# A change to a kernel

A Trainium2 kernel in raw Bass. Each change is traced through the code before it is run; then its result is given, and at the end why.

## The inputs

From the reference program:

~~~python
D_MODEL = 1024
BATCH = 1
SEQ = 512
DEPTH = 2
N_BRANCH = 4
BRANCH_WIDTH = 512
CONV_TAPS = 3
SC_WIDTH = BRANCH_WIDTH
NSA_HEADS = 8
NSA_KV_GROUPS = 2
NSA_HPG = NSA_HEADS // NSA_KV_GROUPS
NSA_HEAD_DIM = BRANCH_WIDTH // NSA_HEADS
CMP_BLOCK = 32
CMP_STRIDE = 16
SEL_BLOCK = 64
SEL_TOP_N = 16
SEL_Q_CHUNK = 32
WINDOW = 512
WIN_Q_BLOCK = 128
ROPE_THETA = 500000.0
ROPE_DIM = NSA_HEAD_DIM // 4
FORCE_SCORE = 1.0e4
RET_HEADS = 4
RET_HEAD_DIM = BRANCH_WIDTH // RET_HEADS
RET_CHUNK = 128
RET_THETA = 10000.0
POOL_WINDOWS = (2, 4, 8, 16)
POOL_GROUPS = 4
POOL_GROUP_DIM = BRANCH_WIDTH // POOL_GROUPS
D_FF = 2816
EPS = 1e-6
NEG_INF = -1e30
IN_SPLITS = (3 * SC_WIDTH, NSA_HEADS * NSA_HEAD_DIM, 3 * 2 * NSA_KV_GROUPS * NSA_HEAD_DIM, 3 * NSA_HEADS, 4 * BRANCH_WIDTH, BRANCH_WIDTH, N_BRANCH * D_MODEL)
D_IN = sum(IN_SPLITS)
kernel_name = 'hybrid_gated_parallel_mixer'
_drawn_inputs = setup_inputs
def setup_inputs(seed: int = 0) -> dict:
    key = jax.random.key(seed)
    ks = jax.random.split(key, 21)
    f32 = jnp.float32
    Dh = NSA_HEAD_DIM
    def nrm(k, shape, scale):
        return jax.random.normal(k, shape, f32) * scale
    def gain(k, shape):
        return 1.0 + 0.02 * jax.random.normal(k, shape, f32)
    return {
        'x': nrm(ks[0], (BATCH, SEQ, D_MODEL), 1.0),
        'norm1_g': gain(ks[1], (DEPTH, D_MODEL)),
        'w_in': nrm(ks[2], (DEPTH, D_MODEL, D_IN), D_MODEL ** -0.5),
        'b_gate': nrm(ks[3], (DEPTH, N_BRANCH * D_MODEL), 0.02),
        'sc_conv': nrm(ks[4], (DEPTH, CONV_TAPS, SC_WIDTH), CONV_TAPS ** -0.5),
        'cmp_pe': nrm(ks[5], (DEPTH, CMP_BLOCK, Dh), 0.1),
        'cmp_w1_k': nrm(ks[6], (DEPTH, CMP_BLOCK, Dh, Dh), (CMP_BLOCK * Dh) ** -0.5),
        'cmp_w2_k': nrm(ks[7], (DEPTH, Dh, Dh), Dh ** -0.5),
        'cmp_w1_v': nrm(ks[8], (DEPTH, CMP_BLOCK, Dh, Dh), (CMP_BLOCK * Dh) ** -0.5),
        'cmp_w2_v': nrm(ks[9], (DEPTH, Dh, Dh), Dh ** -0.5),
        'ret_gn_g': gain(ks[10], (DEPTH, BRANCH_WIDTH)),
        'pool_w': nrm(ks[11], (DEPTH, POOL_GROUPS, POOL_GROUP_DIM, POOL_GROUP_DIM), POOL_GROUP_DIM ** -0.5),
        'pool_scale': gain(ks[12], (DEPTH, BRANCH_WIDTH)),
        'w_branch': nrm(ks[13], (DEPTH, N_BRANCH, BRANCH_WIDTH, D_MODEL), BRANCH_WIDTH ** -0.5),
        'w_o': nrm(ks[14], (DEPTH, D_MODEL, D_MODEL), D_MODEL ** -0.5),
        'norm2_g': gain(ks[15], (DEPTH, D_MODEL)),
        'w_up': nrm(ks[16], (DEPTH, D_MODEL, 2 * D_FF), D_MODEL ** -0.5),
        'ffn_conv': nrm(ks[17], (DEPTH, CONV_TAPS, D_FF), CONV_TAPS ** -0.5),
        'w_down': nrm(ks[18], (DEPTH, D_FF, D_MODEL), D_FF ** -0.5),
        'final_norm_g': gain(ks[19], (D_MODEL,)),
    }
def setup_inputs(seed=0):
    import zlib
    import numpy as np
    out = dict(_drawn_inputs(seed))
    spreads = {}
    factors = {'b_gate': 7.152,
     'ret_gn_g': 7.104,
     'pool_scale': 4.795,
     'norm2_g': 2.95,
     'final_norm_g': 8.054,
     'cmp_pe': 5.866,
     'cmp_w1_k': 3.63,
     'cmp_w2_k': 3.745}
    for name, (base, spread) in spreads.items():
        noise = np.random.default_rng([zlib.crc32(name.encode()), seed]).standard_normal(out[name].shape)
        drawn = base * np.exp(spread * noise) if base else spread * noise
        out[name] = jnp.asarray(drawn.astype(out[name].dtype))
    for name, factor in factors.items():
        out[name] = (out[name] * factor).astype(out[name].dtype)
    return out
~~~

## The kernel

This version passes the check below. Parts that the changes do not touch are left out, as marked.

~~~python
from contextlib import ExitStack
import numpy as np
import concourse.bass as bass
from concourse import mybir
F32 = mybir.dt.float32
F32R = mybir.dt.float32r
ALU = mybir.AluOpType
ACT = mybir.ActivationFunctionType
AX = mybir.AxisListType
P = 128
S = 512
D = 1024
DC = D // P
LAYERS = 2
BW = 512
BC = BW // P
FF = 2816
FC = FF // P
HEADS, KV_GROUPS, DH = 8, 2, 64
BLOCK, STRIDE = 32, 16
NCMP = (S - BLOCK) // STRIDE + 1
RH, RD = 4, 128
POOLS = (2, 4, 8, 16)
EPS = 1e-6
NEG = -1e30
QT = S // P
CH = 8
RING = 3
A_GROUPS = 12
B_GROUPS = 32
J_GROUPS = 6
J0 = A_GROUPS + B_GROUPS
O0 = J0 + DC * J_GROUPS
U0 = O0 + DC
D0 = U0 + 2 * FC
DG = 3
GROUPS = D0 + DC * DG
assert GROUPS % RING == 0 and J_GROUPS % RING == 0
TJ0 = J0
TO0 = TJ0 + DC * 8
TU0 = TO0 + DC
TD0 = TU0 + 2 * FC
TILES = TD0 + DC
assert TILES % 2 == 0
A_TILES = ["k_cmp", "v_cmp", "k_slc", "k_win", "v_slc", "v_win", "q0", "q1", "q2", "q3", "gate", "pad"]
RET0 = [0, 16, 20, 24]
SC0 = [4, 7, 10, 29]
RET_SLOT = [70, 80, 96, 112]
POOL0 = [28, 13, 14, 15]
POOL_SLOT = [127, 83, 99, 115]
B_TILES = [None] * B_GROUPS
for _h in range(RH):
    B_TILES[RET0[_h]:RET0[_h] + 4] = [("rq", _h), ("rk", _h), ("rv", _h), ("rg", _h)]
for _j in range(BC):
    B_TILES[SC0[_j]:SC0[_j] + 3] = [("c", _j), ("h", _j), ("b", _j)]
    B_TILES[POOL0[_j]] = ("u", _j)
UNITS = 2 * QT * HEADS
SLOTS = 4 * B_GROUPS
SIDE = [[] for _ in range(SLOTS)]
UNIT_SLOT = 4
for _n in range(UNITS + 4):
    _e, _qi = SIDE[UNIT_SLOT + _n], _n // 16
    if _n < UNITS and _n % 16 == 0:
        _e.append(("cmp_scores", _qi))
    if _n < UNITS and _n % 16 == 2:
        _e.append(("cmp_scale", _qi))
    if _n < UNITS and _n % 16 == 4:
        _e.append(("cmp_turn", _qi))
    if _n % 2 == 0 and _n < UNITS:
        _e += [("scores", _n), ("scores", _n + 1)]
    if _n % 2 and _n < UNITS:
        _e.append(("scale", _n - 1))
    if _n % 2 and _n >= 5:
        _e.append(("values", _n - 5))
    if _n % 2 and 3 <= _n < UNITS + 2:
        _e += [("turn", _n - 3), ("turn", _n - 2)]
for _h in range(RH):
    _n0 = RET_SLOT[_h]
    SIDE[4 * (RET0[_h] + 3) + 3].append(("ret_turn", _h))
    for _m in range(QT):
        SIDE[_n0 + _m].append(("ret_scores", _h, _m))
        SIDE[_n0 + _m + 1].append(("ret_values", _h, _m))
    SIDE[_n0 + 5].append(("ret_gate", _h))
    SIDE[_n0 + 6].append(("ret_var", _h))
    SIDE[_n0 + (8 if _h < RH - 1 else 12)].append(("ret_end", _h))
    SIDE[POOL_SLOT[_h]].append(("pool", _h))
SIDE[2].append(("gate",))
for _b in range(B_GROUPS - 1):
    for _k in range(4):
        if B_TILES[_b][0] == "b":
            SIDE[4 * (_b + 1) + _k].append(("conv", B_TILES[_b][1], _k))
        if B_TILES[_b][0] == "u":
            SIDE[4 * (_b + 1) + _k].append(("mean", B_TILES[_b][1], _k))
        if B_TILES[_b][0] in ("rq", "rk") and _k < 2:
            SIDE[4 * (_b + 2) + 1 + _k].append(("rotate", B_TILES[_b], _k))
SEQUENCE = [_e for _slot in SIDE for _e in _slot]
S_USES = ["sumsq1", "hid_k", "hid_v", "kc", "vc", "kc_swap"]
S_USES += [_e for _e in SEQUENCE if _e[0] in ("gate", "cmp_scores", "scores", "ret_scores", "ret_var", "pool")]
S_USES += ["sumsq2"]
T_USES = ["v_slc", "v_win"]
for _e in SEQUENCE:
    if _e[0] in ("turn", "ret_turn"):
        T_USES.append(_e)
    if _e[0] == "cmp_turn":
        T_USES += [(*_e, 0), (*_e, 1)]
assert len(S_USES) % 2 == 0 and len(T_USES) % 2 == 0
V_MADE = ["win_k", "win_v", "k0", "k1", "arg_k", "hid_k", "q0", "arg_v", "q1", "hid_v", "q2", "q3", "kc"]
A_MADE = ["hid_k", "hid_v", "gate"]
for _slot in SIDE:
    for _e in _slot:
        if _e[0] in ("cmp_scores", "scores", "ret_gate", "ret_var") or _e[0] == "ret_values" and _e[2] == QT - 1:
            A_MADE.append(_e)
        if _e[0] == "scale":
            A_MADE += [_e, ("scale", _e[1] + 1)]
        if _e[0] in ("cmp_scores", "cmp_scale", "scale"):
            V_MADE.append(_e)
        if _e[0] == "mean" and _e[2] == 3:
            V_MADE.append(("u", _e[1]))
        if _e[0] == "rotate" and _e[2] == 1:
            V_MADE.append(_e[1])
V_MADE.append("branches")
PV = UNITS + RH * QT
OUTS = QT + RH
def _columns(parts):
    at, out = 0, {}
    for name, n in parts:
        out[name] = at
        at += n
    return out, at
VEC, NVEC = _columns([("norm1", DC), ("norm2", DC), ("b_gate", 4 * DC), ("sc_conv", 3 * BC), ("ret_gn", BC),
                      ("pool_scale", BC), ("ffn_conv", 3 * FC), ("pe", BLOCK), ("w2k", P), ("w2v", P)])
CON, NCON = _columns([("ident", P), ("swap", P), ("ones", P), ("causal", S), ("cmp_mask", QT * NCMP), ("seen", 1),
                      ("eps", 1), ("cos_a", S), ("sin_a", S), ("cos_c", NCMP), ("sin_c", NCMP), ("cos_r", S),
                      ("sin_r", S), ("pool_fix", 16 * 4)])
def build(nc, xT, weights, vec, w1, pool_w, consts, decay, out):
    with ExitStack() as ctx:
        sem = lambda name: ctx.enter_context(nc.semaphore(name))
        KB = 1024
        base = (nc.sbuf_base + 127) // 128 * 128
        def at(name, shape, dt, offset):
            n = 4 * int(np.prod(shape[1:]))
            assert base + offset + n <= nc.sbuf_usable_end, (name, offset)
            return nc.alloc_sbuf_tensor_at(name, shape, dt, offset=base + offset)
        x = at("x", [P, DC, S], F32, 0)
        xg_hi = at("xg_hi", [P, DC, S], F32R, 16 * KB)
        xg_lo = at("xg_lo", [P, DC, S], F32R, 32 * KB)
        w_raw = at("w_raw", [P, RING, CH * P], F32, 48 * KB)
        w_hi = at("w_hi", [P, RING, CH * P], F32R, 60 * KB)
        w_lo = at("w_lo", [P, RING, CH * P], F32R, 72 * KB)
        Y = 84 * KB
        y_hi = [at(f"y_hi{n}", [P, BC, S], F32R, Y + n * 16 * KB) for n in range(4)]
        y_lo = [at(f"y_lo{n}", [P, BC, S], F32R, Y + n * 16 * KB + 8 * KB) for n in range(4)]
        qT = at("qT", [P, 4, S], F32, Y + 48 * KB)
        kT = at("kT", [P, 2, S], F32, Y + 56 * KB)
        v_nat = at("v_nat", [P, 2, QT, P], F32, Y + 60 * KB)
# ... lines 156 to 162 left out
        W = Y + 64 * KB
# ... lines 164 to 182 left out
        R = W + 32 * KB
# ... lines 184 to 208 left out
        def C(name, n, rows=P):
            return con[0:rows, CON[name]:CON[name] + n]
        def V(name, i=0, n=1):
            return vc_[:, VEC[name] + i:VEC[name] + i + n]
        ident, swap, ones = C("ident", P), C("swap", P), C("ones", P)
        bank = lambda name: ctx.enter_context(nc.psum_tensor(name, [P, S], F32))
# ... lines 215 to 222 left out
        acc_free = sem("acc_free")
        s_done, s_free = sem("s_done"), sem("s_free")
        t_done, t_free = sem("t_done"), sem("t_free")
        pv_done, o_free = sem("pv_done"), sem("o_free")
        con_ready = sem("con_ready")
        vec_ready = sem("vec_ready")
        w1_ready = [sem("w1k_ready"), sem("w1v_ready")]
        x_in = [sem(f"x_in{c}") for c in range(DC)]
        pool_w_ready = sem("pool_w_ready")
        dec_ready = [sem("dec_ready0"), sem("dec_ready1")]
        rot_ready = [sem("rot_ready0"), sem("rot_ready1")]
        v_made = sem("v_made")
        a_made = sem("a_made")
        xg_ready = sem("xg_ready")
        ssq_ready = sem("ssq_ready")
        sq_ready = sem("sq_ready")
        root_ready = sem("root_ready")
        ssq_zero = sem("ssq_zero")
        tanh_ready = sem("tanh_ready")
        mrg_ready = sem("mrg_ready")
        conv_ready = sem("conv_ready")
        silu_ready = sem("silu_ready")
        act_ready = sem("act_ready")
        y_ready = sem("y_ready")
        stored = sem("stored")
        rows_done = sem("rows_done")
        passed = sem("passed")
        chain = sem("chain")
        chain_j, chain_f, chain_d = sem("chain_j"), sem("chain_f"), sem("chain_d")
        def s_use(L, name):
            return L * len(S_USES) + S_USES.index(name) + 1
        def t_use(L, name):
            return L * len(T_USES) + T_USES.index(name) + 1
        def v_count(L, name):
            return L * len(V_MADE) + V_MADE.index(name) + 1
        def a_count(L, name):
            return L * len(A_MADE) + A_MADE.index(name) + 1
        def s_of(name):
            return s_bank[S_USES.index(name) % 2]
        def t_of(name):
            return t_bank[T_USES.index(name) % 2]
        ROT = {n: i for i, n in enumerate(["k0", "k1", "q0", "q1", "q2", "q3"])}
        for h in range(RH):
            ROT[("rq", h)], ROT[("rk", h)] = 6 + 2 * h, 7 + 2 * h
        ROT_DMA = 16 * (3 * 4 + RH * 2)
        def rot_value(L, name):
            i = ROT[name] // 2
            return L * ROT_DMA + 16 * (4 * (i + 1) if i < 3 else 12 + 2 * (i - 2))
        A_AT = {"k0": 2, "k1": 3, "q0": 6, "q1": 7, "q2": 8, "q3": 9}
        def alone(engine):
            engine.sem_inc(passed, 1)
        def unit(u):
            return u // 16, u // 2 % 2, u % 16 // 4 + 4 * (u % 2)
        def pr_of(u):
            return (pr, pr_odd)[u // 2 % 2][:, u % 2, 0:(unit(u)[0] + 1) * P]
        block = ctx.enter_context(nc.Block())
        @block.sync
        def _(sp):
            def load_group(g, slot):
                sp.dma_start(w_raw[:, slot, :],
                             weights[bass.ds(g, 1), :, :].rearrange("a p n -> (a p) n")).then_inc(raw_ready[slot], 16)
            def load_groups(L, first, last):
                with sp.Fori(0, (last - first) // RING) as t:
                    for k in range(RING):
                        g = L * GROUPS + t * RING + (first + k)
                        sp.wait_ge(lo_ready, 1 + g - (RING - 1))
                        load_group(g + 0, (first + k) % RING)
            load_group(0, 0)
            sp.dma_start(vc_[:, :], vec[0, :, :]).then_inc(vec_ready, 16)
            sp.dma_start(x[:, 0, :], xT[:, 0, :]).then_inc(x_in[0], 16)
            for c in range(1, DC):
# ... lines 294 to 316 left out
        def _(pool):
            pool.sem_inc(lo_ready, 1)
            with pool.Fori(0, LAYERS * GROUPS // RING) as t:
                for k in range(RING):
                    pool.wait_ge(hi_ready, t * RING + (k + 1))
                    nc.gpsimd.tensor_tensor(w_lo[:, k, :], w_raw[:, k, :], w_hi[:, k, :].bitcast(F32),
                                            ALU.subtract).then_inc(lo_ready, 1)
        @block.scalar
        def _(act):
            def ahead(L, g, loop=None, per=0):
                at_g = L * (2 * GROUPS) + 2 * g
                turns = L * (16 * GROUPS // RING) + 16 * ((g + 2) // RING + 1)
                if loop is not None:
                    at_g = at_g + loop * (2 * per)
                    turns = turns + loop * (16 * per // RING)
                slot = (g + 2) % RING
                act.wait_ge(halves, 1 + at_g)
                act.wait_ge(raw_ready[slot], turns)
                nc.scalar.activation(w_hi[:, slot, :], w_raw[:, slot, :], ACT.Copy).then_inc(hi_ready, 1)
            def root(use, L):
                act.wait_ge(s_done, s_use(L, use))
                act.wait_ge(con_ready, 16)
                nc.scalar.activation(rstd[:, :], s_of(use)[:, :], ACT.Sqrt, bias=C("eps", 1),
                                     scale=1.0 / D).then_inc(root_ready, 1)
            def rotate_partners(L, name):
                i = ROT[name]
                dst = rot[:, i % 2, :]
                if isinstance(name, str):
                    act.wait_ge(acc_free, 1 + L * TILES + (A_AT[name] + 2))
                    if i >= 2:
                        before = [n for n, k in ROT.items() if k == i - 2][0]
                        act.wait_ge(v_made, v_count(L, before))
                    src = kT[:, int(name[1]), :] if name[0] == "k" else qT[:, int(name[1]), :]
                    for g in range(KV_GROUPS):
                        o = 64 * g
                        act.dma_start(dst[o:o + 8, :], src[o + 8:o + 16, :]).then_inc(rot_ready[i % 2], 16)
                        act.dma_start(dst[o + 8:o + 16, :], src[o:o + 8, :]).then_inc(rot_ready[i % 2], 16)
                else:
                    act.wait_ge(acc_free, 1 + L * TILES + (A_GROUPS + B_TILES.index(name) + 2))
                    before = [n for n, k in ROT.items() if k == i - 2][0]
                    act.wait_ge(v_made, v_count(L, before))
                    src = (rq if name[0] == "rq" else rk)[:, name[1] % 2, :]
                    act.dma_start(dst[0:64, :], src[64:128, :]).then_inc(rot_ready[i % 2], 16)
                    act.dma_start(dst[64:128, :], src[0:64, :]).then_inc(rot_ready[i % 2], 16)
# ... lines 361 to 366 left out
            with act.Fori(0, LAYERS) as L:
                for g in range(A_GROUPS):
# ... lines 369 to 374 left out
                    if g in (5, 8):
                        kind = "k" if g == 5 else "v"
                        act.wait_ge(v_made, v_count(L, f"arg_{kind}"))
                        nc.scalar.activation(hid_a, hid_a, ACT.Tanh, scale=0.7978845608028654).then_inc(a_made, 1)
# ... lines 379 to 381 left out
                for b in range(B_GROUPS):
                    ahead(L, A_GROUPS + b)
                    if 0 < b and B_TILES[b - 1][0] in ("rq", "rk"):
                        rotate_partners(L, B_TILES[b - 1])
                    for h in range(RH):
                        if b == 14 + 4 * h:
                            if h >= 2:
                                act.wait_ge(s_free, 1 + s_use(L, ("ret_scores", h - 2, QT - 1)) + 1)
                            act.dma_start(dec[:, h % 2, :], decay[h, :, :]).then_inc(dec_ready[h % 2], 16)
                    if b == 15:
# ... lines 392 to 394 left out
                    for n in range(4 * b, 4 * b + 4):
                        for e in SIDE[n]:
# ... lines 397 to 400 left out
                            elif e[0] == "scores":
                                u = e[1]
                                act.wait_ge(s_free, 1 + s_use(L, e) + 1)
                                nc.scalar.activation(pr_of(u), pr_of(u), ACT.Exp, bias=nmax[:, u % 2:u % 2 + 1], scale=-1.0,
                                                     accum_out=den[:, u % 4:u % 4 + 1]).then_inc(a_made, 1)
# ... lines 406 to 409 left out
                            elif e[0] == "ret_gate":
                                act.wait_ge(acc_free, 1 + L * TILES + (A_GROUPS + B_TILES.index(("rg", e[1])) + 2))
                                nc.scalar.activation(rg_t[:, :], rg[:, :], ACT.Tanh, scale=0.5).then_inc(a_made, 1)
                            elif e[0] == "ret_values" and e[2] == QT - 1:
                                act.wait_ge(o_free, 1 + L * OUTS + (QT + e[1] + 2))
                                nc.scalar.activation(pT[:, 1, :], pT[:, 0, :], ACT.Square).then_inc(a_made, 1)
                            elif e[0] == "ret_var":
# ... lines 417 to 434 left out
                def up(i, g, loop=None):
                    for k in range(2):
                        if loop is None:
                            ahead(L, g + k)
                        else:
                            ahead(L, g + k, loop, 2 * 3)
                        if i is None and k == 0:
# ... lines 442 to 445 left out
                        if k == 1:
                            act.wait_ge(conv_ready, L * FC + (1 if i is None else i + 1))
                            nc.scalar.activation(work[:, 2, :], work[:, 1, :], ACT.Tanh, scale=0.5).then_inc(silu_ready, 1)
                up(None, U0)
                with act.Fori(0, (FC - 1) // 3) as t:
                    for k in range(3):
                        up(t * 3 + (k + 1), U0 + 2 + 2 * k, t)
                with act.Fori(0, DC // 2) as t:
                    for k in range(2):
                        for m in range(DG):
                            ahead(L, D0 + DG * k + m, t, 2 * DG)
                        act.wait_ge(acc_free, 1 + L * TILES + t * 2 + (TD0 + k + 2))
                        act.wait_ge(con_ready, 16)
                        nc.scalar.activation(work[:, 2 + k, :], x[:, bass.ds(t * 2 + k, 1), :], ACT.Square).then_inc(sq_ready, 1)
            act.wait_ge(s_done, LAYERS * len(S_USES) + 1)
            nc.scalar.activation(rstd[:, :], s_bank[0][:, :], ACT.Sqrt, bias=C("eps", 1),
                                 scale=1.0 / D).then_inc(root_ready, 1)
        @block.vector
        def _(dve):
            ve = nc.vector
            made = {"s": 0, "t": 0, "v": 0}
            class Chain:
                def __init__(self, s):
                    self.s, self.base, self.n = s, 0, 0
                def __call__(self, ins):
                    self.n += 1
                    ins.then_inc(self.s, 1)
                    dve.wait_ge(self.s, self.base + self.n)
                def turn(self, base, n):
                    self.base, self.n, self.per = base, 0, n
                def end(self):
                    assert self.n == self.per, (self.s, self.n)
            then = Chain(chain)
            def split_x(c, gain, x_c, hi, lo):
                then_ = current[0]
                then_(ve.tensor_scalar(hi, x_c, gain, None, ALU.mult))
                ve.scalar_tensor_tensor(out=lo, in0=x_c, scalar=gain, in1=hi.bitcast(F32),
                                        op0=ALU.mult, op1=ALU.subtract).then_inc(xg_ready, 1)
            current = [then]
            for s in (acc_free, s_free, t_free, o_free, pv_done):
                dve.sem_inc(s, 2)
            for s in (mrg_ready, act_ready):
                dve.sem_inc(s, 1)
            then(ve.memset(small[:, :], 0.0))
            dve.wait_ge(vec_ready, 16)
            for c in range(DC):
                dve.wait_ge(x_in[c], 16)
                split_x(c, V("norm1", c), x[:, c, :], xg_hi[:, c, :], xg_lo[:, c, :])
            for c in range(DC):
                dve.wait_ge(sq_ready, c + 1)
                if c == 0:
                    ve.tensor_copy(ssq[:, :], first_sq[:, 0, :]).then_inc(ssq_ready, 1)
                else:
                    dve.wait_ge(ssq_ready, c)
                    ve.tensor_tensor(ssq[:, :], ssq[:, :], first_sq[:, c, :], ALU.add).then_inc(ssq_ready, 1)
            CHAIN0 = then.n
            SSQ0 = DC
            with dve.Fori(0, LAYERS) as L:
                then.turn(CHAIN0 + L * CHAIN_LAYER, CHAIN_LAYER)
                current[0] = then
                def take(T, out, in1=None, op=ALU.mult, count=None):
                    dve.wait_ge(halves, 1 + L * (2 * GROUPS) + 2 * (T + 1))
                    ve.tensor_tensor(out, acc[T % 2][0:out.shape[0], :], rstd[0:out.shape[0], :], op).then_inc(acc_free, 1)
                    dve.wait_ge(acc_free, 1 + L * TILES + (T + 2))
                def s_wait(name):
                    dve.wait_ge(s_done, s_use(L, name))
                def s_end(ins, name, wait=False):
                    made["s"] += 1
                    assert S_USES.index(name) + 1 == made["s"], name
                    ins.then_inc(s_free, 1)
                    if wait:
                        dve.wait_ge(s_free, 1 + s_use(L, name) + 1)
                def t_wait(name):
                    dve.wait_ge(t_done, t_use(L, name))
                def t_end(ins, name):
                    made["t"] += 1
                    assert T_USES.index(name) + 1 == made["t"], name
                    ins.then_inc(t_free, 1)
                def v_end(ins, name, wait=False):
                    made["v"] += 1
                    assert V_MADE.index(name) + 1 == made["v"], name
                    ins.then_inc(v_made, 1)
                    if wait:
                        dve.wait_ge(v_made, v_count(L, name))
                def inverse_root(use, n):
                    dve.wait_ge(root_ready, 2 * L + (n + 1))
                    ins = ve.reciprocal(rstd[:, :], rstd[:, :])
                    s_end(ins, use, wait=True)
                def rotate(name, z, cos, sin, parts=(0, 1)):
                    i = ROT[name]
                    r = rot[:, i % 2, :]
                    if 0 in parts:
                        dve.wait_ge(rot_ready[i % 2], rot_value(L, name))
                        ve.tensor_tensor(r, r, C(sin, S), ALU.mult).then_inc(chain, 1)
                        then.n += 1
                        then(ve.tensor_tensor(z, z, C(cos, S), ALU.mult))
                    if 1 in parts:
                        v_end(ve.tensor_tensor(z, z, r, ALU.add), name)
                def rotate_ret(e):
                    kind, h = e[1]
                    rotate(e[1], (rq if kind == "rq" else rk)[:, h % 2, :], "cos_r", "sin_r", (e[2],))
                def windows(src, dst, name):
                    view = src.rearrange("p (m r) -> p r m", r=STRIDE)
                    for a in range(2):
                        pe_ = V("pe", a * STRIDE, STRIDE).unsqueeze(2).to_broadcast([P, STRIDE, NCMP])
                        ins = ve.tensor_tensor(dst[:, a * STRIDE:(a + 1) * STRIDE, :], view[:, :, a:a + NCMP], pe_, ALU.add)
                        if a == 0:
                            ins.then_inc(chain, 1)
                            then.n += 1
                    v_end(ins, name)
                def gelu_arg(kind):
                    s_wait(f"hid_{kind}")
                    s_end(ve.tensor_copy(hid, s_of(f"hid_{kind}")[:, 0:NCMP]), f"hid_{kind}", wait=True)
                    then(ve.tensor_tensor(hid_a, hid, hid, ALU.mult))
                    then(ve.tensor_scalar(hid_a, hid_a, 0.044715, 1.0, ALU.mult, ALU.add))
                    v_end(ve.tensor_tensor(hid_a, hid_a, hid, ALU.mult), f"arg_{kind}")
                def gelu(kind):
                    dve.wait_ge(a_made, a_count(L, f"hid_{kind}"))
                    v_end(ve.scalar_tensor_tensor(out=hid, in0=hid_a, scalar=1.0, in1=hid,
                                                  op0=ALU.add, op1=ALU.mult), f"hid_{kind}")
# ... lines 566 to 612 left out
                def gate(e):
                    s_wait(e)
                    s_end(ve.tensor_scalar(gates[:, :, :], s_of(e)[:, :].rearrange("p (k n) -> p k n", k=QT)[:, :, 0:3 * HEADS],
                                           1.0, 0.5, ALU.add, ALU.mult), e, wait=True)
                def gate_over_sum(qi, branch, sums):
                    then(ve.reciprocal(scale8, sums))
                    g3 = gates[:, qi, :].rearrange("p (h b) -> p b h", b=3)[:, branch, :]
                    then(ve.tensor_tensor(scale8, scale8, g3, ALU.mult))
                def cmp_scores(e):
                    qi = e[1]
                    s_wait(e)
                    src = s_of(e)[:, 0:HEADS * 32].rearrange("p (h n) -> p h n", h=HEADS)[:, :, 0:NCMP]
                    m = C("cmp_mask", QT * NCMP).rearrange("p (q n) -> p q n", q=QT)[:, qi, :]
                    s_end(ve.tensor_tensor(cmp_p[:, :, :], src, m.unsqueeze(1).to_broadcast([P, HEADS, NCMP]), ALU.add), e, wait=True)
                    then(ve.tensor_reduce(c_max, cmp_p[:, :, :], AX.X, ALU.max))
                    v_end(ve.tensor_tensor(cmp_p[:, :, :], cmp_p[:, :, :], c_max.unsqueeze(2).to_broadcast([P, HEADS, NCMP]),
                                           ALU.subtract), e)
                def cmp_scale(e):
                    qi = e[1]
                    dve.wait_ge(a_made, a_count(L, ("cmp_scores", qi)))
                    then(ve.tensor_reduce(c_den, cmp_p[:, :, :], AX.X, ALU.add))
                    gate_over_sum(qi, 0, c_den)
                    if qi == 0:
                        then(ve.tensor_scalar(scale8, scale8, C("seen", 1), None, ALU.mult))
                    v_end(ve.tensor_tensor(cmp_p[:, :, :], cmp_p[:, :, :], scale8.unsqueeze(2).to_broadcast([P, HEADS, NCMP]),
                                           ALU.mult), e)
                def scores(e):
                    u = e[1]
                    w = (unit(u)[0] + 1) * P
                    s_wait(e)
                    alone(dve)
                    s_end(ve.tensor_tensor_reduce(pr_of(u), s_of(e)[:, 0:w], C("causal", S)[:, S - w:S],
                                                  -(DH ** -0.5), 3e38, ALU.add, ALU.min, nmax[:, u % 2:u % 2 + 1]), e)
                def scale(e):
                    u = e[1]
                    qi, br, j = unit(u)
                    sums, out_ = den[:, u % 4:u % 4 + 2], scl[:, u % 4:u % 4 + 2]
                    dve.wait_ge(a_made, a_count(L, ("scores", u + 1)))
                    then(ve.reciprocal(out_, sums))
                    g2 = gates[:, qi, :].rearrange("p (g h b) -> p b h g", g=2, b=3)[:, 1 + br, j, :]
                    v_end(ve.tensor_tensor(out_, out_, g2, ALU.mult), e)
                def turn(e):
                    u = e[1]
                    w = (unit(u)[0] + 1) * P
                    t_wait(e)
                    dve.wait_ge(pv_done, 1 + L * PV + u)
                    t_end(ve.tensor_copy(pT[:, u % 2, 0:w], t_of(e)[:, 0:w]), e)
                def values(e):
                    u = e[1]
                    if u % 16 != 14:
                        return
                    qi = unit(u)[0]
                    dve.wait_ge(pv_done, 1 + L * PV + (u + 3))
                    src = o_bank[qi % 2][:, :].rearrange("p (j n) -> p j n", j=BC)
                    hi, lo = (y[1][:, :, qi * P:(qi + 1) * P] for y in (y_hi, y_lo))
                    then(ve.tensor_copy(hi, src))
                    ve.tensor_tensor(lo, src, hi.bitcast(F32), ALU.subtract).then_inc(o_free, 1)
                def cmp_turn(e):
                    for half in range(2):
                        t_wait((*e, half))
                        dve.wait_ge(pv_done, 1 + L * PV + (16 * e[1] + 1))
                        t_end(ve.tensor_copy(cmp_pT[0:NCMP, half, :], t_of((*e, half))[0:NCMP, :]), (*e, half))
                def ret_scores(e):
                    h, m = e[1], e[2]
                    w = S - m * P
                    s_wait(e)
                    if m == 0:
                        dve.wait_ge(dec_ready[h % 2], L * 32 + 16 * (h // 2 + 1))
                    r = QT * h + m
                    dve.wait_ge(pv_done, 1 + L * PV + (UNITS + r))
                    s_end(ve.tensor_tensor(pr[:, m % 2, 0:w], s_of(e)[:, 0:w], dec[:, h % 2, 0:w], ALU.mult), e)
                def ret_values(e):
                    h, m = e[1], e[2]
                    if m < QT - 1:
                        return
                    dve.wait_ge(pv_done, 1 + L * PV + (UNITS + QT * h + QT + 1))
                    ve.tensor_copy(pT[:, 0, :], o_bank[h % 2][:, :]).then_inc(o_free, 1)
                    dve.wait_ge(o_free, 1 + L * OUTS + (QT + h + 2))
                def ret_turn(e):
                    t_wait(e)
                    src = t_of(e)[:, :].rearrange("p (k n) -> p k n", k=QT)
                    then(ve.tensor_reduce(v_sum, src, AX.X, ALU.add))
                    t_end(ve.scalar_tensor_tensor(out=rv[:, :, :], in0=v_sum.unsqueeze(2).to_broadcast([P, QT, RD]),
                                                  scalar=-1.0 / RD, in1=src, op0=ALU.mult, op1=ALU.add), e)
                def ret_gate(e):
                    dve.wait_ge(a_made, a_count(L, e))
                    then(ve.scalar_tensor_tensor(out=rg[:, :], in0=rg_t[:, :], scalar=1.0, in1=rg[:, :],
                                                 op0=ALU.add, op1=ALU.mult))
                def ret_var(e):
                    dve.wait_ge(a_made, a_count(L, e))
                    s_end(ve.reciprocal(pT[:, 1, :], pT[:, 1, :]), e, wait=True)
                def split_y(n, j, src):
                    hi, lo = y_hi[n][:, j, :], y_lo[n][:, j, :]
                    then(ve.tensor_copy(hi, src))
                    then(ve.tensor_tensor(lo, src, hi.bitcast(F32), ALU.subtract))
                def ret_end(e):
                    h = e[1]
                    o = pT[:, 0, :]
                    then(ve.scalar_tensor_tensor(out=o, in0=o, scalar=V("ret_gn", h), in1=pT[:, 1, :],
                                                 op0=ALU.mult, op1=ALU.mult))
                    then(ve.scalar_tensor_tensor(out=o, in0=o, scalar=0.5, in1=rg[:, :], op0=ALU.mult, op1=ALU.mult))
                    split_y(2, h, o)
                def pool(e):
                    g = e[1]
                    s_wait(e)
                    sc_ = V("pool_scale", g)
                    hi, lo = y_hi[3][:, g, :], y_lo[3][:, g, :]
                    then(ve.tensor_scalar(hi, s_of(e)[:, :], sc_, None, ALU.mult))
                    s_end(ve.scalar_tensor_tensor(out=lo, in0=s_of(e)[:, :], scalar=sc_, in1=hi.bitcast(F32),
                                                  op0=ALU.mult, op1=ALU.subtract), e)
                def conv(e):
# ... lines 724 to 733 left out
                    elif part == 2:
                        then(ve.tensor_copy(hi, y))
                    else:
                        then(ve.tensor_tensor(lo, y, hi.bitcast(F32), ALU.subtract))
                def mean(e):
                    g, part = e[1], e[2]
                    u, n = sc[:, 0, :], POOLS[g]
                    buf = lambda k: u if k == 0 else sc[:, 1 + k % 2, :]
                    if part <= g:
                        src, dst, k = buf(part), buf(part + 1), 1 << part
                        then(ve.tensor_copy(dst[:, 0:k], src[:, 0:k]))
                        then(ve.tensor_tensor(dst[:, k:S], src[:, k:S], src[:, 0:S - k], ALU.add))
                    if part == 3:
# ... lines 747 to 749 left out
                        v_end(ve.scalar_tensor_tensor(out=pooled[g], in0=src, scalar=1.0 / n, in1=u, op0=ALU.mult, op1=ALU.subtract),
                              ("u", g), wait=True)
                steps = {"gate": gate, "cmp_scores": cmp_scores, "scores": scores, "turn": turn, "values": values,
                         "cmp_turn": cmp_turn, "cmp_scale": cmp_scale, "scale": scale, "ret_scores": ret_scores,
                         "ret_values": ret_values, "ret_turn": ret_turn, "ret_gate": ret_gate, "ret_var": ret_var,
                         "ret_end": ret_end, "pool": pool, "conv": conv, "mean": mean, "rotate": rotate_ret}
                for b in range(B_GROUPS):
# ... lines 757 to 760 left out
                    T = A_GROUPS + b
# ... lines 762 to 790 left out
                def add_square(buf, value, c):
                    dve.wait_ge(sq_ready, value)
                    dve.wait_ge(ssq_ready, value - 1)
                    ve.tensor_tensor(ssq[:, :], ssq[:, :], work[:, buf, :], ALU.add).then_inc(ssq_ready, 1)
                dve.wait_ge(v_made, v_count(L, "branches"))
                for j in range(DC):
                    T = TO0 + j
# ... lines 798 to 805 left out
                def up(i, T_gate, cf, halves_gate, acc_gate):
                    u, c, t, v = (work[:, k, :] for k in range(4))
                    tap = lambda k: (V("ffn_conv", 3 * i + k) if isinstance(i, int)
                                     else vc_[:, bass.ds(i * 3 + (VEC["ffn_conv"] + k), 1)])
                    dve.wait_ge(act_ready, 1 + L * FC + i)
                    dve.wait_ge(halves, 1 + halves_gate)
# ... lines 812 to 823 left out
                    if isinstance(i, int):
                        hi, lo, t3 = act_hi[:, i, :], act_lo[:, i, :], t
                    else:
                        hi, lo, t3 = act_hi[:, bass.ds(i, 1), :], act_lo[:, bass.ds(i, 1), :], work[:, 2:3, :]
                    alone(dve)
                    cf(ve.tensor_copy(hi, t3))
                    ve.tensor_tensor(lo, t3, hi.bitcast(F32), ALU.subtract).then_inc(act_ready, 1)
                inverse_root("sumsq2", 1)
                assert made == {"s": len(S_USES), "t": len(T_USES), "v": len(V_MADE)}
                up(0, TU0, then, L * (2 * GROUPS) + 2 * (U0 + 1), L * TILES + (TU0 + 2))
                then.end()
# ... lines 835 to 864 left out
            dve.wait_ge(root_ready, 2 * LAYERS + 1)
            ve.reciprocal(rstd[:, :], rstd[:, :]).then_inc(s_free, 1)
            dve.wait_ge(s_free, 1 + LAYERS * len(S_USES) + 2)
            for c in range(DC):
                ve.scalar_tensor_tensor(out=x[:, c, :], in0=x[:, c, :], scalar=V("norm1", c), in1=rstd[:, :],
                                        op0=ALU.mult, op1=ALU.mult).then_inc(y_ready, 1)
        @block.tensor
        def _(pe):
# ... lines 873 to 875 left out
            def product(tile, slot, chunk, right_hi, right_lo, first, last):
                w_h, w_l = (w[:, slot, chunk * P:(chunk + 1) * P] for w in (w_hi, w_lo))
                mm(tile, w_h, right_hi, start=first, stop=False)
                mm(tile, w_h, right_lo, start=False, stop=False)
                return mm(tile, w_l, right_hi, start=False, stop=last)
            with pe.Fori(0, LAYERS) as L:
                used.update(s=0, t=0)
                def group_here(g, loop=None, per=0):
                    v = L * GROUPS + (g + 1)
                    if loop is not None:
                        v = v + loop * per
                    pe.wait_ge(hi_ready, v)
                    pe.wait_ge(lo_ready, 1 + v)
                def tile_free(T, loop=None, per=0):
                    v = L * TILES + T
                    if loop is not None:
                        v = v + loop * per
                    pe.wait_ge(acc_free, 1 + v)
                def quarter(g, q, tile, wait=False):
                    for c in (2 * q, 2 * q + 1):
                        if wait:
                            pe.wait_ge(xg_ready, L * 16 + (c + 1 + wait - 1))
                        ins = product(tile[:, :], g % RING, c, xg_hi[:, c, :], xg_lo[:, c, :], c == 0, c == CH - 1)
                    if q % 2:
                        ins.then_inc(halves, 1)
                def projection(g, tile, wait=False, norm=None):
                    for q in range(4):
                        quarter(g, q, tile, wait)
                        if norm and q == 2:
                            sum_squares(*norm)
                def s_begin(name):
                    used["s"] += 1
                    assert S_USES.index(name) + 1 == used["s"], name
                    pe.wait_ge(s_free, 1 + L * len(S_USES) + S_USES.index(name))
                    return s_of(name)
                def t_begin(name):
                    used["t"] += 1
                    assert T_USES.index(name) + 1 == used["t"], name
                    pe.wait_ge(t_free, 1 + L * len(T_USES) + T_USES.index(name))
                    return t_of(name)
                def last_wait():
                    pe.wait_ge(con_ready, 16)
                def sum_squares(use, value):
                    pe.wait_ge(ssq_ready, value)
                    b = s_begin(use)
                    last_wait()
                    mm(b[:, :], ones, ssq[:, :], start=True, stop=True).then_inc(s_done, 1)
                def compress(kind, w1_, win, i):
                    pe.wait_ge(v_made, v_count(L, f"win_{kind}"))
                    pe.wait_ge(w1_ready[i], L * 64 + 64)
                    b = s_begin(f"hid_{kind}")
                    last_wait()
                    for l in range(BLOCK):
                        ins = mm(b[:, 0:NCMP], w1_[:, l, :], win[:, l, :], start=(l == 0), stop=(l == BLOCK - 1))
                    ins.then_inc(s_done, 1)
                def turn4(name, src):
                    b = t_begin(name)
                    last_wait()
                    for k in range(QT):
                        ins = nc.tensor.transpose(b[:, k * P:(k + 1) * P], src[:, k * P:(k + 1) * P], ident)
                    ins.then_inc(t_done, 1)
                for g, name in enumerate(A_TILES):
                    group_here(g)
                    tile_free(g)
                    if name == "pad":
                        for _ in range(2):
                            mm(acc[1][:, 0:2], w_hi[:, g % RING, 0:P], xg_hi[:, 0, 0:2], start=True, stop=True).then_inc(halves, 1)
                    else:
                        projection(g, acc[g % 2], wait=1 if g == 0 else False)
                    if g == 1:
                        sum_squares("sumsq1", L * 16 + DC)
# ... lines 947 to 955 left out
                    if g == 9:
# ... lines 957 to 960 left out
                        b = s_begin("kc_swap")
                        pe.wait_ge(s_free, 1 + s_use(L, "kc") + 1)
                        last_wait()
                        mm(b[:, 0:NCMP], swap, kc[:, 0:NCMP], start=True, stop=True).then_inc(s_done, 1)
# ... lines 965 to 968 left out
                def gate(e):
                    pe.wait_ge(a_made, a_count(L, "gate"))
                    b = s_begin(e)
                    alone(pe)
                    for k in range(QT):
                        ins = nc.tensor.transpose(b[:, k * P:k * P + 32], sc[0:32, 2, k * P:(k + 1) * P], ident[0:32, 0:32])
                    ins.then_inc(s_done, 1)
# ... lines 976 to 988 left out
                def scores(e):
                    qi, br, h = unit(e[1])
                    w = (qi + 1) * P
                    r = slice(64 * (h // 4), 64 * (h // 4) + 64)
                    b = s_begin(e)
                    last_wait()
                    mm(b[:, 0:w], qT[r, h % 4, qi * P:(qi + 1) * P], kT[r, br, 0:w], start=True, stop=True).then_inc(s_done, 1)
                def turn(e):
                    u = e[1]
                    pe.wait_ge(a_made, a_count(L, ("scale", u)))
                    b = t_begin(e)
                    last_wait()
                    for k in range(unit(u)[0] + 1):
                        ins = nc.tensor.transpose(b[:, k * P:(k + 1) * P], pr_of(u)[:, k * P:(k + 1) * P], ident)
                    ins.then_inc(t_done, 1)
                def values(e):
                    u = e[1]
                    qi, br, j = unit(u)
                    pe.wait_ge(t_free, 1 + t_use(L, ("turn", u + 1)) + 1)
                    if u % 16 == 0:
                        pe.wait_ge(o_free, 1 + L * OUTS + qi)
                    last_wait()
                    products = [(v_nat[:, br, k, :], pT[:, :, k * P:(k + 1) * P]) for k in range(qi + 1)]
                    if br == 1:
                        products.append((vc[0:NCMP, :], cmp_pT[0:NCMP, :, j * P:(j + 1) * P]))
                    for k, (v, p) in enumerate(products):
                        for half in range(2):
                            d = slice(DH * half, DH * half + DH)
                            ins = mm(o_bank[qi % 2][d, j * P:(j + 1) * P], v[:, d], p[:, half, :],
                                     start=(br == 0 and k == 0), stop=(br == 1 and k == qi + 1))
                            if k == len(products) - 1:
                                ins.then_inc(pv_done, 1)
                def cmp_turn(e):
                    pe.wait_ge(v_made, v_count(L, ("cmp_scale", e[1])))
                    for half in range(2):
                        b = t_begin((*e, half))
                        last_wait()
                        for i in range(4):
                            ins = nc.tensor.transpose(b[0:NCMP, i * P:(i + 1) * P], cmp_p[:, 4 * half + i, :], ident)
                        ins.then_inc(t_done, 1)
                def ret_turn(e):
                    pe.wait_ge(acc_free, 1 + L * TILES + (A_GROUPS + B_TILES.index(("rv", e[1])) + 2))
                    turn4(e, rv_T[:, :])
                def ret_scores(e):
                    h, m = e[1], e[2]
                    if m == 0:
                        pe.wait_ge(v_made, v_count(L, ("rk", h)))
                    b = s_begin(e)
                    last_wait()
                    mm(b[:, 0:S - m * P], rk[:, h % 2, m * P:(m + 1) * P], rq[:, h % 2, m * P:S],
                       start=True, stop=True).then_inc(s_done, 1)
                def ret_values(e):
                    h, m = e[1], e[2]
                    pe.wait_ge(s_free, 1 + s_use(L, ("ret_scores", h, m)) + 1)
                    if m == 0:
                        pe.wait_ge(t_free, 1 + t_use(L, ("ret_turn", h)) + 1)
                        pe.wait_ge(o_free, 1 + L * OUTS + (QT + h))
                    last_wait()
                    mm(o_bank[h % 2][:, m * P:S], rv[:, m, :], pr[:, m % 2, 0:S - m * P],
                       start=(m == 0), stop=(m == QT - 1)).then_inc(pv_done, 1)
                def ret_var(e):
                    pe.wait_ge(a_made, a_count(L, ("ret_values", e[1], QT - 1)))
                    b = s_begin(e)
                    last_wait()
                    mm(b[:, :], ones, pT[:, 1, :], start=True, stop=True).then_inc(s_done, 1)
                def pool(e):
                    g = e[1]
                    if g == 1:
                        pe.wait_ge(pool_w_ready, L * 16 + 16)
                    pe.wait_ge(v_made, v_count(L, ("u", g)))
                    b = s_begin(e)
                    last_wait()
                    mm(b[:, :], sc[:, 3, g * P:(g + 1) * P], pooled[g], start=True, stop=True).then_inc(s_done, 1)
                steps = {"gate": gate, "cmp_scores": cmp_scores, "scores": scores, "turn": turn, "values": values,
                         "cmp_turn": cmp_turn, "ret_scores": ret_scores, "ret_values": ret_values,
                         "ret_turn": ret_turn, "ret_var": ret_var, "pool": pool}
                for b in range(B_GROUPS):
# ... lines 1066 to 1099 left out
                for k in range(2):
                    group_here(U0 + k)
                    tile_free(TU0 + k)
                    projection(U0 + k, acc[k], wait=DC + 1 if k == 0 else False,
                               norm=("sumsq2", L * 16 + 2 * DC) if k == 0 else None)
                assert used == {"s": len(S_USES), "t": len(T_USES)}
                with pe.Fori(0, (FC - 1) // 3) as t:
                    for k in range(6):
# ... lines 1108 to 1124 left out
            pe.wait_ge(ssq_ready, LAYERS * 16 + DC)
            pe.wait_ge(s_free, 1 + LAYERS * len(S_USES))
            mm(s_bank[0][:, :], ones, ssq[:, :], start=True, stop=True).then_inc(s_done, 1)
CHAIN_LAYER, CHAIN_J, CHAIN_F, CHAIN_D = 185, 4, 15, 2
def _constants():
    con = np.zeros((P, NCON), np.float32)
    def put(name, a):
        con[0:a.shape[0], CON[name]:CON[name] + a.shape[1]] = a
# ... lines 1133 to 1147 left out
    def angles(theta, half, pos):
        inv = np.power(np.float32(theta), -np.arange(half, dtype=np.float32) / np.float32(half))
        a = (pos.astype(np.float32)[None, :] * inv[:, None]).astype(np.float32)
        return np.cos(a).astype(np.float32), np.sin(a).astype(np.float32)
    for suffix, pos in (("a", np.arange(S)), ("c", ends)):
        c, s = angles(500000.0, 8, pos)
        cos, sin = np.ones((P, len(pos)), np.float32), np.zeros((P, len(pos)), np.float32)
        for o in (0, 64):
            cos[o:o + 8], cos[o + 8:o + 16] = c, c
# ... lines 1157 to 1162 left out
    for g, n in enumerate(POOLS):
        con[:, CON["pool_fix"] + 16 * g:CON["pool_fix"] + 16 * g + n - 1] = n / np.arange(1, n, dtype=np.float32)
    log_g = np.log1p(-np.exp2(-5.0 - np.arange(RH)))
    diff = (f - p)[None]
    dec = np.where(diff >= 0, np.exp(np.maximum(diff, 0) * log_g[:, None, None]), 0) * RD ** -0.5
    return con, dec.astype(np.float32)
def _tiles(w):
    k, m = w.shape
    return w.reshape(k // P, P, m // P, P).transpose(2, 1, 0, 3)
def _weights(w_in, w_branch, w_o, w_up, w_down):
    at = np.cumsum([0, 3 * BW, HEADS * DH, 3 * 2 * KV_GROUPS * DH, 3 * HEADS, 4 * BW, BW])
# ... lines 1174 to 1192 left out
    downs = [down[j, :, CH * m:CH * (m + 1)] for j in range(DC) for m in range(DG)]
    return np.stack([*a, *b, *js, *_tiles(w_o), *ups, *downs]).reshape(GROUPS, P, CH * P)
def kernel(**inputs):
    import concourse.bacc as bacc
# ... lines 1197 to 1201 left out
    def cols(a, n):
        return a.reshape(-1, n, P).transpose(2, 1, 0).reshape(P, -1)
    def diagonal(w):
        out = np.zeros((P, *w.shape[:-2], P), np.float32)
        for g in range(KV_GROUPS):
            out[g * DH:(g + 1) * DH, ..., g * DH:(g + 1) * DH] = np.moveaxis(w, -2, 0)
        return out
# ... lines 1209 to 1223 left out
    args = [nc.dram_tensor(f"{n}_dram", a.shape, F32, kind="ExternalInput").ap() for n, a in arrays.items()]
    out = nc.dram_tensor("out_dram", (P, DC, S), F32, kind="ExternalOutput").ap()
# ... lines 1226 to 1230 left out
~~~

## The check

Each version is built for the chip and then run in the instruction-level simulator with its race detector on. The run must end, and the outputs must be finite and agree with the reference within bounds. A version can fail by a data race, a semaphore race, a deadlock, NaN or inf, wrong values, a read of memory that it has not written, or a refusal by the build. The simulator fills memory that was never written with NaN and refuses most reads of bytes that still belong to an earlier tile.

## Change 1, to the kernel above

~~~diff
--- before.py
+++ after.py
@@ -45,7 +45,7 @@
 A_TILES = ["k_cmp", "v_cmp", "k_slc", "k_win", "v_slc", "v_win", "q0", "q1", "q2", "q3", "gate", "pad"]
 RET0 = [0, 16, 20, 24]
 SC0 = [4, 7, 10, 29]
-RET_SLOT = [70, 80, 96, 112]
+RET_SLOT = [68, 80, 96, 112]
 POOL0 = [28, 13, 14, 15]
 POOL_SLOT = [127, 83, 99, 115]
 B_TILES = [None] * B_GROUPS
@@ -119,7 +119,7 @@
         if _e[0] == "rotate" and _e[2] == 1:
             V_MADE.append(_e[1])
 V_MADE.append("branches")
-PV = UNITS + RH * QT
+PV_MADE = [_x for _e in SEQUENCE for _x in ([_e, ("values", _e[1] + 1)] if _e[0] == "values" else [_e] if _e[0] == "ret_values" else [])]
 OUTS = QT + RH
 def _columns(parts):
     at, out = 0, {}
@@ -257,6 +257,8 @@
             return L * len(V_MADE) + V_MADE.index(name) + 1
         def a_count(L, name):
             return L * len(A_MADE) + A_MADE.index(name) + 1
+        def pv_count(L, name):
+            return L * len(PV_MADE) + PV_MADE.index(name) + 1
         def s_of(name):
             return s_bank[S_USES.index(name) % 2]
         def t_of(name):
@@ -482,7 +484,7 @@
                 ve.scalar_tensor_tensor(out=lo, in0=x_c, scalar=gain, in1=hi.bitcast(F32),
                                         op0=ALU.mult, op1=ALU.subtract).then_inc(xg_ready, 1)
             current = [then]
-            for s in (acc_free, s_free, t_free, o_free, pv_done):
+            for s in (acc_free, s_free, t_free, o_free):
                 dve.sem_inc(s, 2)
             for s in (mrg_ready, act_ready):
                 dve.sem_inc(s, 1)
@@ -655,14 +657,15 @@
                     u = e[1]
                     w = (unit(u)[0] + 1) * P
                     t_wait(e)
-                    dve.wait_ge(pv_done, 1 + L * PV + u)
+                    if u >= 2:
+                        dve.wait_ge(pv_done, pv_count(L, ("values", u - 2)))
                     t_end(ve.tensor_copy(pT[:, u % 2, 0:w], t_of(e)[:, 0:w]), e)
                 def values(e):
                     u = e[1]
                     if u % 16 != 14:
                         return
                     qi = unit(u)[0]
-                    dve.wait_ge(pv_done, 1 + L * PV + (u + 3))
+                    dve.wait_ge(pv_done, pv_count(L, ("values", u + 1)))
                     src = o_bank[qi % 2][:, :].rearrange("p (j n) -> p j n", j=BC)
                     hi, lo = (y[1][:, :, qi * P:(qi + 1) * P] for y in (y_hi, y_lo))
                     then(ve.tensor_copy(hi, src))
@@ -670,7 +673,8 @@
                 def cmp_turn(e):
                     for half in range(2):
                         t_wait((*e, half))
-                        dve.wait_ge(pv_done, 1 + L * PV + (16 * e[1] + 1))
+                        if e[1]:
+                            dve.wait_ge(pv_done, pv_count(L, ("values", 16 * e[1] - 1)))
                         t_end(ve.tensor_copy(cmp_pT[0:NCMP, half, :], t_of((*e, half))[0:NCMP, :]), (*e, half))
                 def ret_scores(e):
                     h, m = e[1], e[2]
@@ -679,13 +683,14 @@
                     if m == 0:
                         dve.wait_ge(dec_ready[h % 2], L * 32 + 16 * (h // 2 + 1))
                     r = QT * h + m
-                    dve.wait_ge(pv_done, 1 + L * PV + (UNITS + r))
+                    if r >= 2:
+                        dve.wait_ge(pv_done, pv_count(L, ("ret_values", (r - 2) // QT, (r - 2) % QT)))
                     s_end(ve.tensor_tensor(pr[:, m % 2, 0:w], s_of(e)[:, 0:w], dec[:, h % 2, 0:w], ALU.mult), e)
                 def ret_values(e):
                     h, m = e[1], e[2]
                     if m < QT - 1:
                         return
-                    dve.wait_ge(pv_done, 1 + L * PV + (UNITS + QT * h + QT + 1))
+                    dve.wait_ge(pv_done, pv_count(L, e))
                     ve.tensor_copy(pT[:, 0, :], o_bank[h % 2][:, :]).then_inc(o_free, 1)
                     dve.wait_ge(o_free, 1 + L * OUTS + (QT + h + 2))
                 def ret_turn(e):
~~~

### Trace

1. Hunks in order.
 - `RET_SLOT[0]` 70 to 68: moves `ret_scores`, `ret_values`, `ret_gate`, `ret_var` and `ret_end` of head 0, so it reorders `SEQUENCE`, `S_USES`, `A_MADE`.
 - `PV` is replaced by the list `PV_MADE`; `pv_count` is added.
 - `pv_done` loses the initial `sem_inc` of 2.
 - DVE `turn` (writes `pT`), `values` (reads `o_bank`), `cmp_turn` (writes `cmp_pT`), `ret_scores` (writes `pr`), `ret_values` (reads `o_bank`, writes `pT`): each `pv_done` wait is renamed to an indexed count, with no wait for the first uses.

2. Slots around the move. `UNIT_SLOT` is 4 and `UNITS` is 2*4*8 = 64. Slot 66 (n=62) holds scores 62 and 63. Slot 67 (n=63) holds scale 62, values 58, turn 60 and 61. Slot 68 holds no unit work. Slot 69 (n=65) holds values 60, turn 62, turn 63. Slot 71 (n=67) holds values 62. Head 0 appends behind these:
 - 68: ret_scores 0
 - 69: ret_values 0, ret_scores 1
 - 70: ret_values 1, ret_scores 2
 - 71: ret_values 2, ret_scores 3
 - 72: ret_values 3
 - 73, 74, 76: gate, var, end.
 Head 0 now overlaps the last units, where before its first `ret_values` followed values 62.

3. Does `PV_MADE` match PE's increments? PE `values` increments once per half at the last product, two per event; the list gives `_e` and `("values", _e[1] + 1)`. PE `ret_values` increments once. Length is 64+16 = 80 per layer. The tail order is values 60, 61 (indices 60, 61), ret (0,0), (0,1) at 62, 63, values 62, 63 at 64, 65, ret (0,2), (0,3) at 66, 67. PE issues in exactly this order, and the Trainium skill's TensorE page says matmuls complete in program order. The old formula would have counted ret (0,0) as values 62; the list repairs that.

4. Is the offset right without the initial 2? Old turn u=10 waited 1+10 = 11 with base 2, meaning 9 completions, values 8. New: index of values 8 plus 1 = 9. Same. Turn 62 waits 61, values 60; turn 63 waits 62, values 61. `values` 62 waits index 65+1 = 66, so both halves of bank 1 are finished. `cmp_turn` 1 waits values 15: 16, old 18 minus 2. For L=1 each adds 80. All remaining printed increments of `pv_done` come from PE, so no foreign increment can satisfy a wait.

5. Are the omitted waits safe in layer 1? Turn 0 and 1 write `pT`, `cmp_turn` 0 writes `cmp_pT`, with no pv wait. In layer 0 DVE already waited for ret (3,3), the last entry (80), in `ret_values`, so every previous PE `values` read is finished and observed by DVE. `pT[:, 1]` was also read by PE in `ret_var` 3; Act waits `s_done` there, and DVE waits Act's `a_made` behind it. The Act Square on it precedes that matmul. These orders close both accesses.

6. Does `ret_scores` (0,0) overwrite live `pr`? `pr_of(60)` has 60//2%2 = 0, so units 60 and 61 use `pr`; units 62 and 63 have 31%2 = 1 and use `pr_odd`. DVE turns 60 and 61 in slot 67 each ran `t_wait`, so the transposes out of `pr[:, 0]` and `pr[:, 1]` are over before slot 68. Those transposes waited on `a_made` of scale 60/61, putting Act's last writes before as well. r=0 and r=1 thus need no pv wait. r=2 waits ret (0,0) = 63, r=3 waits ret (0,1) = 64, and r=4 (head 1) waits ret (0,2) = 67. Each names the last reader of that `pr` half.

7. PSUM output banks. Units of qi=3 accumulate in `o_bank[1]`; head 0 in `o_bank[0]`. Each tensor is [128,512] fp32, a whole 2 KiB bank, so a `start` in bank 0 clears no bits of bank 1 (the Trainium skill: a zero region is one bank by its quadrants). PE waits `o_free` >= 1+4 = 5 for head 0: base 2 plus evacuations qi 0, 1, 2, and qi=2 is the last user of bank 0. Evacuation of qi=3 stays fourth (slot 71), head 0 fifth (slot 72), so head 1's wait of 6 still means qi=3 evacuated, and 7 still means head 0 evacuated. A DVE read of bank 1 in slot 71 meets PE in bank 0 only.

8. `pT` against the interleave. `ret_values` (0,0) to (0,2) read `pr` and `rv`, not `pT`. DVE writes `pT[:, 0]` in slot 72 after waiting 68, behind values 62 and 63 (66). Act's Square to `pT[:, 1]` waits `o_free` 7, behind the same.

9. Score banks. `S_USES` keeps its length; scores 62, 63, then ret_scores (0,0), (0,1)... still alternate, and between slot 66 and 74 no other S user appears. The first pool use is at slot 83. PE, DVE and the list all walk one sequence, so the `used` and `made` asserts hold. `T_USES` is unchanged because `ret_turn` stays at slot 15.

10. Can the new order deadlock? PE slot 68 needs scores 62 freed (DVE slot 66). PE slot 69: values 60 needs turn 61 (DVE 67); turn transposes need `t_free` and scale 62/63; ret_values 0 needs DVE ret_scores 0 in 68; then it issues ret_scores 1. DVE slot 69: turn 62 needs values 60, issued earlier by PE; ret_scores 1 follows. Slot 70: DVE r=2 needs ret (0,0), already issued. Slot 71: PE values 62 needs turn 63; DVE evacuates after 66, then r=3 needs 64. Slot 72: PE needs r=3 freed. No arrow points forward.

11. Inputs and neighbours of head 0. `rq`/`rk` come from groups 0 and 1, `rv` from slot 15, `dec[:, 0]` is loaded at b=14 (slot 56) and awaited at m=0. `rg` of head 1 is group 19, after `ret_gate` at slot 73; `ret_end` at 76 precedes its take. Rotations for head 1 at 73, 74, 77, 78 use `rot`, a separate name. Act's `ret_gate` follows its slot-72 `o_free` wait, hence follows all unit work. `y_hi[3]`, `y_lo[3]` lie over `qT`, `kT`, `v_nat`, but the first pool write is slot 83, after values 63 has been awaited. The allocations of `pr_odd`, `rg_t` and others are left out, as are some Act and DVE lines; nothing printed retains `PV`. The `then` count stays 185 since no `then` call is added or removed.

12. Weighing: no printed fault is found. The riskiest access is DVE writing `pr[:, 0]` at slot 68 while units 62 and 63 are still open; it closes by `pr_of` placing those in `pr_odd` and by `t_wait(e)` of turns 60 and 61. The reordered pv counts close with `PV_MADE`. The forecast is a pass, with hidden aliases as the residual risk.

Verdict before the run: it passes the check (chance of passing: 90 in 100).

### Result

The version passed the check.

## Why change 1 passed

A near version failed with a data race:

~~~text
PsumBankConflict: PSUM bank conflict (core 0): DVE READ(o1) and the earlier PE WRITE(o1) both use PSUM bank 7, partitions 64-95, and nothing orders them: the earlier instruction is PE instruction #1267 and engine DVE is only synchronized with PE instructions through #1266.
Prior Instruction I-7162 :  PE Matmult out=[dt.float32@o1_set+33152:[[512, 64], [1, 128]]] in=[dt.float32@cmp_pT_68_set+896:[[1024, 31], [1, 128]], dt.float32@vc_72_set+64:[[128, 31], [1, 64]]] start_tensor_calc=False stop_tensor_calc=True tile_size=(32, 64) tile_position=(0, 64)  update:S[pv_done]++1
[cut]
~~~

From that version to this one (the hunks that bear on the fault; 3 others are left out):

~~~diff
--- before.py
+++ after.py
@@ -120,5 +120,5 @@
             V_MADE.append(_e[1])
 V_MADE.append("branches")
-PV = UNITS + RH * QT
+PV_MADE = [_x for _e in SEQUENCE for _x in ([_e, ("values", _e[1] + 1)] if _e[0] == "values" else [_e] if _e[0] == "ret_values" else [])]
 OUTS = QT + RH
 def _columns(parts):
@@ -258,4 +258,6 @@
         def a_count(L, name):
             return L * len(A_MADE) + A_MADE.index(name) + 1
+        def pv_count(L, name):
+            return L * len(PV_MADE) + PV_MADE.index(name) + 1
         def s_of(name):
             return s_bank[S_USES.index(name) % 2]
@@ -483,5 +485,5 @@
                                         op0=ALU.mult, op1=ALU.subtract).then_inc(xg_ready, 1)
             current = [then]
-            for s in (acc_free, s_free, t_free, o_free, pv_done):
+            for s in (acc_free, s_free, t_free, o_free):
                 dve.sem_inc(s, 2)
             for s in (mrg_ready, act_ready):
@@ -663,5 +666,5 @@
                         return
                     qi = unit(u)[0]
-                    dve.wait_ge(pv_done, 1 + L * PV + (u + 3))
+                    dve.wait_ge(pv_done, pv_count(L, ("values", u + 1)))
                     src = o_bank[qi % 2][:, :].rearrange("p (j n) -> p j n", j=BC)
                     hi, lo = (y[1][:, :, qi * P:(qi + 1) * P] for y in (y_hi, y_lo))
@@ -681,5 +685,5 @@
                     r = QT * h + m
                     if r >= 2:
-                        dve.wait_ge(pv_done, 1 + L * PV + (UNITS + r))
+                        dve.wait_ge(pv_done, pv_count(L, ("ret_values", (r - 2) // QT, (r - 2) % QT)))
                     s_end(ve.tensor_tensor(pr[:, m % 2, 0:w], s_of(e)[:, 0:w], dec[:, h % 2, 0:w], ALU.mult), e)
                 def ret_values(e):
~~~

The easiest place to break is the count of `pv_done` once head 0's retention products slip in before units 62 and 63. PE's completions then end: values 60, 61 (61st, 62nd), ret (0,0), (0,1) (63rd, 64th), values 62, 63 (65th, 66th), ret (0,2), (0,3).

`PV_MADE` lists this order from `SEQUENCE`. `dve.wait_ge(pv_done, pv_count(L, ("values", u + 1)))` therefore asks for 66 in layer 0, with no initial 2, before DVE reads `o_bank[1]`.

The near version asked for `1 + L * PV + (u + 3)` = 66 with 2 already in the semaphore, so 64 completions. Its `ret_scores` (0,2), just before, asked for 67, so 65. DVE thus knew of values 62, the first half, but not of the second. The message fits: DVE synchronized through #1266, conflict with #1267, whose `tile_position=(0, 64)` and partitions 64-95 are half 1. The output offset 33152 is 64*512 + 384, the j=3 columns.

The deciding rule comes from the code: a total count names an event only if the formula follows the issue order. The PSUM page supplies in-order matmul completion and the bank conflict.

The trace in hindsight. The forecast was right. Steps 3 and 4 decided it: they derived the interleaved order and the wait of 66 that covers both halves. The near run supports step 3's remark on the old formula.

Step 1 is false in "so it reorders `SEQUENCE`, `S_USES`, `A_MADE`". `SEQUENCE` changes. The last unit entries of the other two lie in slots 66 and 67, and head 0's entries keep their order, so both lists are unchanged.

Step 12 ranks the `pr` write as riskiest, while the near run failed on DVE's read of `o_bank[1]`; step 4 had closed that.

Step 11 rests partly on left-out lines: when the `rg` take happens and where the unprinted buffers lie. The pass settles its doubt about hidden aliases for the simulator only; a chip run is not run.

To carry over. When a schedule move interleaves two kinds of event that increment one semaphore, list the completions in issue order and recount each wait, initial value included, against the exact last event it must cover, both halves of a unit too.
